# A change to a kernel

A Trainium2 kernel in Tile. Each change is traced through the code before it is run; then its result is given, and at the end why.

## The inputs

From the reference program:

~~~python
D_MODEL = 1024
BATCH = 1
SEQ = 256
DEPTH = 2
N_MIXERS = 2
EPS = 1e-6
BLOCK = 128
RET_HEADS = D_MODEL // 256
RET_DK = 256
RET_DV = 2 * RET_DK
RET_QK = RET_HEADS * RET_DK
RET_V = RET_HEADS * RET_DV
RET_IN = 2 * RET_QK + 2 * RET_V
ROPE_BASE = 10000.0
SB_HEADS = D_MODEL // 64
SB_DH = 64
SB_IN = 3 * SB_HEADS * SB_DH
D_FF = 2816
CONV_W = 3
DEPTH_2 = 1
D_MIX = D_MODEL
D_MLSTM = D_MIX // 2
D_MOBA = D_MIX - D_MLSTM
MLSTM_HEADS = 4
MLSTM_HEAD_DIM = D_MLSTM // MLSTM_HEADS
MLSTM_CHUNK = 64
CONV_WIDTH = 4
MOBA_HEADS = 8
MOBA_HEAD_DIM = D_MOBA // MOBA_HEADS
MOBA_BLOCK = 256
MOBA_TOPK = 3
MOBA_Q_CHUNK = 32
N_GROUPS = 4
EXPERTS_PER_GROUP = 8
N_EXPERTS = N_GROUPS * EXPERTS_PER_GROUP
EXPERT_TOPK = 2
D_EXPERT = 512
MOE_ROW_BLOCK = 256
IN_COLS = 4 * D_MLSTM + 2 * MLSTM_HEADS + 3 * D_MOBA
_drawn_inputs = setup_inputs
def setup_inputs(seed=0):
    out = dict(first_inputs(seed))
    for name, value in second_inputs(seed + 1).items():
        if name != "x":
            out[name + "_2"] = value
    return out
def setup_inputs(seed=0):
    import zlib
    import numpy as np
    out = dict(_drawn_inputs(seed))
    spreads = {}
    factors = {'sb_norm': 3.939,
     'b_ada_2': 3.206,
     'g_norm1_2': 8.0,
     'b_conv_2': 128.002,
     'g_mlstm_head_2': 8.0,
     'g_norm2_2': 4.693,
     'b_router_group_2': 64.0,
     'b_router_expert_2': 8.0,
     'g_final_2': 20.82}
    for name, (base, spread) in spreads.items():
        noise = np.random.default_rng([zlib.crc32(name.encode()), seed]).standard_normal(out[name].shape)
        drawn = base * np.exp(spread * noise) if base else spread * noise
        out[name] = __import__('jax').numpy.asarray(drawn.astype(out[name].dtype))
    for name, factor in factors.items():
        out[name] = (out[name] * factor).astype(out[name].dtype)
    return out
~~~

## The kernel

This version passes the check below. Parts that the changes do not touch are left out, as marked.

~~~python
import collections
import functools
import inspect
import itertools
from contextlib import ExitStack
import numpy as np
import concourse.bass as bass
import concourse.tile as tile
from concourse import mybir
F32 = mybir.dt.float32
F32R = mybir.dt.float32r
BF16 = mybir.dt.bfloat16
# ... lines 13 to 16 left out
PSUM = bass.MemoryType.PSUM
T = 256
NT = 2
D = 1024
KC = 8
EPS = 1e-6
RH = 4
FB = 22
E = 32
SL = 64
XB = 7
NEG = -1.0e30
RING = 10
SCRATCH = 1024
RING2 = 2
RING3 = 5
# ... lines 33 to 40 stand in the diff
MODS = 6, 5, 5, 6, 10
AHEAD = 6
MIXERS = [(s.split()[0], int(s.split()[1])) for s in (
    "qkm 0, filled 0, qkm 0, taps 0, gates 0, qka 0, qka 0, qkap 0, gatesp 0, vm 0, vm 0, qkmp 0, "
    "filled 0, vm 0, vm 0, ml1 0, va 0, mo1 0, va 0, va 0, va 0, ml2 0, mo2 0, qkm 1, qkm 1, taps 1, "
    "gate 0, qkmp 1, ml3 0, mo3 0, qka 1, qka 1, qkap 1, ml1 1, mo1 1, qkm 2, qkm 2, qka 2, taps 2, "
    "qkmp 2, qka 2, ml2 1, mo2 1, qkm 3, qkap 2, ml3 1, mo3 1, ml1 2, mo1 2, qkm 3, taps 3, more 0, "
    "qkmp 3, om 0, om 0, ml2 2, om 0, om 0, before 0, ml3 2, mo2 2, ml1 3, qka 3, qka 3, qkap 3, ml2 3, "
    "yT 0, flush 0, yt 0, more 0, more 0, mo3 2, yt 1, mo1 3, wout 0, yt 2, wout 0, ml3 3, mo2 3, "
# ... lines 50 to 54 left out
        self.tiles = tiles
# ... lines 56 to 63 left out
        self.st, self.i, self.q = st, i, {}
# ... lines 65 to 69 left out
class Stream:
    def __init__(self, nc, ring, split, plan):
        self.nc, self.split, self.plan = nc, split, plan
        self.slots = [(ring, "ring", RING + SLABS)] * RING
        self.at = 0
# ... lines 75 to 78 left out
        self.quarters = [(c, h) for c, (_, _, s) in enumerate(plan) if s for h in range(4)]
# ... lines 80 to 82 left out
        self.at = self.nd
# ... lines 84 to 89 left out
    def more(self, n=1):
        pool, tag, bufs = self.slots[0]
        self.extend(pool, tag, bufs, n)
    def spare(self):
        assert self.nd >= len(self.plan) and self.free > 0
        t = self.buffer()
        self.nd += 1
        self.free -= 1
        return t
# ... lines 99 to 108 left out
    def release(self, c):
        self.raw.pop(c)
# ... lines 111 to 115 left out
    def ahead(self, n, eng=None):
        while self.ns < len(self.quarters) and self.ns <= n:
# ... lines 118 to 123 left out
            if eng is None:
                self.nc.scalar.activation(hi, src, AF.Copy)
            else:
                eng.tensor_copy(hi, src)
            (eng or self.nc.vector).tensor_tensor(lo, src, hi.bitcast(F32), op=ALU.subtract)
# ... lines 129 to 132 left out
    def quarter(self, i):
        self.ahead(i if self.hold else i + AHEAD)
        self.tick()
        return self.parts.pop(i)
# ... lines 137 to 155 left out
class Body:
    COLS = {"mid": 1024, "rot": 512, "row": 768, "nat": 1024, "gain": 1024, "k2": 512, "k1": 256,
            "kr": 388}
    F32RS = {"mid", "rot", "row"}
    def __init__(self, ctx, tc, a, upto=99):
        self.tc, self.nc, self.arr, self.ctx, self.upto = tc, tc.nc, a, ctx, upto
        pool = lambda name, **k: ctx.enter_context(tc.tile_pool(name=name, bufs=1, **k))
        self.bufs, self.route_tiles = {}, {}
# ... lines 164 to 176 left out
        self.declare(self.const, gain=1)
# ... lines 178 to 180 left out
        for cls, n in (("rot", 2), ("k2", 1)):
            t = [ringp.tile([128, 2048], F32, tag="ring", name="slab", bufs=RING + SLABS) for _ in range(n)]
            self.slabs[cls] = [x[:, o:o + 512] for x in t for o in range(0, 2048, 512)][:6], itertools.count()
            self.slabs[cls, "rest"] = t[-1][:, {"rot": 1024, "k2": 0}[cls]:]
        self.st = Stream(self.nc, ringp, self.xp, self.plan())
    def plan(self):
        a, plan = self.arr, []
        def add(name, arr, idx=None, split=True):
            for i in (range(arr.shape[0]) if idx is None else idx):
                plan.append((name, arr[i], split))
        mods = itertools.product(range(4), range(KC))
        def ada(n):
            for s, kc in itertools.islice(mods, n):
                add("ada", a["ada"][s], [kc], split=False)
# ... lines 195 to 198 left out
        def ffn(l):
            for b in range(FB):
                if b:
                    add("up", a["ffn_u"][l], [b])
                if b % 2 and b > 1:
                    add("down", a["ffn_d"][l], [b // 2 - 1])
            add("down", a["ffn_d"][l], [FB // 2 - 1])
# ... lines 206 to 229 left out
        for e in range(E):
            add("gu", a["gu"][e], split=False)
            if e:
                add("dn", a["dn"][e - 1], split=False)
        add("dn", a["dn"][E - 1], split=False)
# ... lines 235 to 243 left out
    def end_phase(self):
        if self.phase_ctx is not None:
# ... lines 246 to 259 left out
    def small(self, name, n=2):
        return self.const.tile([128, n], F32, tag=f"sm{n}", name=name, bufs=12)
# ... lines 262 to 265 left out
    def banks(self, name):
        if self.psa is not None:
# ... lines 268 to 270 left out
    def accs(self, bank=None):
        return [[(bank or self.a)("acc") for _ in range(2)] for _ in range(NT)]
    def load(self, name, shape, src, eng=None, pool=None):
        t = (pool or self.const).tile(shape, F32, name=name)
        (eng or self.nc.gpsimd).dma_start(out=t, in_=src)
        return t
    def gain(self, src):
        t = self.view("gain", [128, D], "gain")
# ... lines 279 to 288 left out
    def hilo(self, hi, lo, src):
        self.nc.scalar.activation(hi, src, AF.Copy)
        self.nc.vector.tensor_tensor(lo, src, hi.bitcast(F32), op=ALU.subtract)
    def transpose4(self, src, c0, name="tr", p=None):
        p = self.w(name) if p is None else p
# ... lines 294 to 299 left out
    def natural_steps(self, name, xT, evac):
        out = [self.w("nat_ps") for _ in range(NT)]
        for g in range(4):
            hh = self.st.half(name)
            for t in range(NT):
                for k in range(2):
                    kc = g * 2 + k
# ... lines 307 to 311 left out
    def transposed(self, name, xT, outs, split=False):
        if split:
            hs = [self.st.half(name) for _ in outs]
# ... lines 315 to 325 left out
    def rows(self, name, yT, accs, first, last, gate=None, amid=None, begun=None):
# ... lines 327 to 336 left out
        st = self.st
        hs = begun or [st.half(name) for _ in yT]
        st.hold = True
# ... lines 340 to 376 left out
        st.hold = False
# ... lines 378 to 395 left out
    def rms(self, ss, r=None):
# ... lines 397 to 403 left out
    def rec(self, r, out=None):
        out = r if out is None else out
        self.nc.vector.reciprocal(out, r)
        return out
    def rstd(self, ss, out=None):
        return self.rec(self.rms(ss), out)
    def rsqrt(self, s, n, sign=False, eng=None):
        V = eng or self.nc.vector
# ... lines 412 to 517 left out
    def setup(self):
        nc, a = self.nc, self.arr
        V = nc.vector
        self.x = self.const.tile([128, NT, D], F32, name="x")
        row = self.view("nat", [128, D], "row")
# ... lines 523 to 536 left out
        one, zero = self.view("k1", [128, 128], "one")[0:1, :], self.view("k1", [128, 256], "zero").bitcast(BF16)
# ... lines 538 to 545 left out
        y, r, ss = {}, {}, {}
# ... lines 547 to 571 left out
        self.ss = {}
# ... lines 573 to 597 left out
    def retention(self, xT):
        nc = self.nc
        accs = self.accs()
# ... lines 601 to 603 left out
        for h in range(RH + 1):
# ... lines 605 to 643 left out
            ss = self.small("oss")
# ... lines 645 to 666 left out
    def ffn(self, l, xT, then=None):
        nc = self.nc
        accs = self.accs()
        pend = []
        for b in range(FB + 1):
# ... lines 672 to 684 left out
            hT = self.view("rot", [128, 2, T], "hT")
            hT = [hT[:, i, :] for i in range(2)]
# ... lines 687 to 702 left out
    def stick(self, xT):
# ... lines 704 to 713 left out
        st = {}
# ... lines 715 to 721 left out
        def v2(p):
            b = self.w("v")
            for g in range(2):
                hh = self.st.half("sb")
                for t in range(NT):
                    for k in range(4):
                        kc = g * 4 + k
# ... lines 729 to 736 left out
        def scores(p):
# ... lines 738 to 751 left out
            M = self.pair([128, 768], "row", "M")
# ... lines 753 to 799 left out
        accs = self.accs(self.w)
# ... lines 801 to 814 left out
    def entry_norm(self):
        nc = self.nc
        V = nc.vector
# ... lines 818 to 822 left out
        cols = [slice(h * 512, h * 512 + 512) for h in range(2)]
# ... lines 824 to 908 left out
    def mixers(self, xT):
# ... lines 910 to 917 left out
        small, st = self.small, self.st
        S = {}
# ... lines 920 to 925 left out
        def gates_post():
# ... lines 927 to 933 left out
            nc.scalar.activation(lf, lf, AF.Exp, scale=-1.0)
# ... lines 935 to 940 left out
        def o_evac(t, p):
            nc.scalar.activation(og[:, t, :], p, AF.Tanh, scale=0.5)
# ... lines 943 to 947 left out
        def qkm(h):
            p = S["pm", h] = self.w("qkm")
# ... lines 950 to 952 left out
        def taps(h):
            u = S["u", h] = self.view("k2", [128, 2, T], "u")
            self.conv_taps(u, S.pop(("pm", h)), [conv2[:, c * 4 + h, :] for c in range(2)], 4)
        def qkm_post(h):
            u, s = S.pop(("u", h)), {}
            def silu():
                f = s["f"] = self.view("k2", [128, 2, T], "f")
                nc.scalar.activation(f, u, AF.Tanh)
                nc.vector.scalar_tensor_tensor(f, f, 1.0, u, op0=ALU.add, op1=ALU.mult)
            def split():
                qk = S["qkm", h] = self.pair([128, 2, T], "rot", "qkm")
                self.hilo(qk[0], qk[1], s["f"])
            G = self.view("kr", [128, 386], "G")
            for t, (o, e) in enumerate(DL):
                nc.gpsimd.tensor_scalar(G[:, o:e], Cm[:, 257 - (e - o):], lf[:, t, h:h + 1], None, op0=ALU.mult)
            def G2():
                for t, o in enumerate((0, 257)):
                    g = G[:, o:o + 128]
                    nc.vector.scalar_tensor_tensor(g, self.ident, gi[:, t, h:h + 1], g, op0=ALU.mult, op1=ALU.add)
                S["G", h] = G
            st.later(G2, silu, split)
        S["scale"] = []
        def flush():
            while S["scale"]:
                S["scale"].pop(0)()
        def need(*key):
            while key not in S:
                st.tick()
            return S.pop(key)
        def qka(i):
            b = S["pa", i] = self.w("qka")
# ... lines 984 to 986 left out
        def qka_post(i):
            S["qka", i] = self.qk_split(S.pop(("pa", i)))
        def tr3(sc, late):
            p = (self.w if late else self.a)("tr3")
            for b in range(3):
                nc.tensor.transpose(p[:, b * 128:b * 128 + 128], sc[:, b * 128:b * 128 + 128], self.ident)
            r = self.view("row", [128, 2, 384], "scT")
            r = [r[:, i, :] for i in range(2)]
            self.hilo(r[0], r[1], p[:, 0:384])
            return r
        def ml1(h, late=False):
            qk, G = need("qkm", h), need("G", h)
            if late:
                p, b = [self.w("D") for _ in range(2)]
            else:
                p, b = [self.a("D") for _ in range(2)]
# ... lines 1003 to 1006 left out
            for t, (o, e) in enumerate(BL):
# ... lines 1008 to 1010 left out
            m, nm, den, em = small("m"), small("nm"), small("den"), small("em")
            for t, (o, e) in enumerate(DL):
# ... lines 1013 to 1015 left out
            rec = small("rec")
            def exps():
                for t, (o, e) in enumerate(DL):
                    nc.scalar.activation(Dm[:, o:e - 1], Dm[:, o:e - 1], AF.Exp, bias=nm[:, t:t + 1])
                nc.scalar.activation(em, nm, AF.Exp)
            def scores():
                sc = self.view("kr", [128, 384], "sc")
                for t, (o, e) in enumerate(BL):
                    d0 = DL[t][0]
                    nc.vector.scalar_tensor_tensor(sc[:, o:e], b[:, o:e], float(128 ** -0.5), Dm[:, d0:d0 + e - o],
                                                   op0=ALU.mult, op1=ALU.mult, accum_out=den[:, t:t + 1])
                nc.vector.scalar_tensor_tensor(rec, den, -1.0, den, op0=ALU.mult, op1=ALU.max)
                nc.vector.tensor_tensor(rec, rec, em, op=ALU.max)
                nc.vector.reciprocal(rec, rec)
                S["sc", h] = (sc, rec)
                flush()
            st.later(exps, scores)
        def ml2(h, late=False):
            sc, rec = need("sc", h)
            S["m", h] = (tr3(sc, late), rec)
        def ml3(h, late=False):
            scT, rec = S.pop(("m", h))
# ... lines 1038 to 1042 left out
            c = slice(h * 128, h * 128 + 128)
            s = small("hs")
            for t in range(NT):
                nc.scalar.activation(hm[:, t, c], p[:, t * 128:t * 128 + 128], AF.Square,
                                     scale=rec[:, t:t + 1], accum_out=s[:, t:t + 1])
            f = self.rsqrt(s, 128, eng=nc.gpsimd)
            nc.gpsimd.tensor_tensor(f, f, rec, op=ALU.mult)
# ... lines 1050 to 1054 left out
            def scale():
                for t in range(NT):
                    nc.vector.tensor_scalar(hm[:, t, c], hm[:, t, c], f[:, t:t + 1], None, op0=ALU.mult)
                S["hm", h] = True
            S["scale"].append(scale)
        def mo1(i, late=False):
            qk = S.pop(("qka", i))
            if late:
                bs = [self.w("S") for _ in range(2)]
            else:
                bs = [self.a("S") for _ in range(2)]
            for e in range(2):
                r = slice(64 * e, 64 * e + 64)
                for t, (o, n) in enumerate(BL):
# ... lines 1069 to 1071 left out
            m, nm, su = small("mx", 4), small("nmx", 4), small("sum", 4)
            for e in range(2):
                for t, (o, n) in enumerate(BL):
# ... lines 1075 to 1078 left out
            def exps():
                for e in range(2):
                    for t, (o, n) in enumerate(BL):
# ... lines 1082 to 1084 left out
            def sums():
                nc.vector.reciprocal(su, su)
                for e in range(2):
                    for t, (o, n) in enumerate(BL):
                        j = 2 * e + t
                        nc.vector.tensor_scalar(sm[e][:, o:n], sm[e][:, o:n], su[:, j:j + 1], None, op0=ALU.mult)
                    S["p", i, e] = sm[e]
            st.later(exps, sums)
        def mo2(i, late=False):
            for e in range(2):
                S["pT", i, e] = tr3(need("p", i, e), late)
        def mo3(i):
            o = self.w("ha")
            pT = [S.pop(("pT", i, e)) for e in range(2)]
# ... lines 1099 to 1103 left out
            for e in range(2):
                r = slice(64 * e, 64 * e + 64)
                nc.scalar.activation(ha[r, i, :], o[r, e * T:e * T + T], AF.Copy)
        def yt(i):
            S.pop(("hm", i))
# ... lines 1109 to 1113 left out
            nc.scalar.activation(hi[:, 0, :], p, AF.Copy, scale=g)
            nc.scalar.activation(hi[:, 1, :], ha[:, i, :], AF.Copy)
# ... lines 1116 to 1118 left out
        def wout(i):
            if not S.get("accs"):
                S["accs"] = self.accs()
            for j in range(2):
                st.keep = i == 1
                self.rows("mix", [[z[:, 2 * i + j, :] for z in yT]], S["accs"], i + j == 0, False)
# ... lines 1125 to 1127 left out
        def begin(k):
            if k == 0:
                S["hs"] = [st.half("mix") for _ in range(4)]
                st.hold = True
            t, h = k // 2, k % 2
            for i in range(2):
                self.mm3(S["accs"][t][h], [z[:, 4 + i, t * 128:t * 128 + 128] for z in yT],
                         S["hs"][i][h * 512:h * 512 + 512], False, False)
        to = lambda v: lambda t, p: self.hilo(v[0][:, t, :], v[1][:, t, :], p)
# ... lines 1137 to 1139 left out
        def gate(_):
            self.gate = self.view("gain", [128, D], "gate")
# ... lines 1142 to 1145 left out
        late = {i for i, (name, _) in enumerate(MIXERS) if i > MIXERS.index(("wout", 0))}
        ops = {"qkm": qkm, "taps": taps, "qkmp": qkm_post, "gates": lambda _: gates(), "gatesp": lambda _: gates_post(),
               "qka": qka, "qkap": qka_post, "filled": lambda _: self.modt and self.modt.pop(0)(),
# ... lines 1149 to 1154 left out
        for k, (name, i) in enumerate(MIXERS):
# ... lines 1156 to 1160 left out
        accs = S["accs"]
        self.open_experts()
        amid = self.router_norm()
        self.rows("mix", [[z[:, j, :] for z in yT] for j in range(4, 8)], accs, False, True, self.gate, amid, S["hs"])
    def open_experts(self):
# ... lines 1166 to 1168 left out
        mp = self.mp = self.ctx.enter_context(self.tc.tile_pool(name="mp", bufs=1, side="left"))
        del self.slabs["k2"]
        self.declare(mp, k2=2)
        self.gate2 = mp.tile([128, D], F32, name="gate2")
        nc.gpsimd.dma_start(out=self.gate2, in_=self.gates[3][512:1536].partition_broadcast(128))
        self.st.extend(mp, "ring2", RING2, RING2)
    def idle(self, n):
        p = self.w("idle")[:, 0:128]
        for _ in range(n):
            self.nc.tensor.matmul(p, self.ident, self.ident, start=True, stop=True)
    def router_consts(self):
        n = 0
        t = self.const.tile([128, 679], F32, name="early")
        for i, (src, w) in enumerate((("wr", 288), ("br", 36), ("rc", 355))):
            src = self.arr[src]
            src = src.partition_broadcast(128) if i == 1 else src
# ... lines 1185 to 1190 stand in the diff
            self.rc[n] = t[:, o:o + w]
            o += w
    def router_weights(self):
        nc = self.nc
        V = nc.vector
        A, B = self.A2, self.B2 = self.const.tile([128, KC], F32, name="A2"), self.modc[:, 24:32]
        V.scalar_tensor_tensor(A, self.modc[:, 32:40], 1.0, self.gcol[:, 1, :], op0=ALU.add, op1=ALU.mult)
        p = self.w("brp")
        for kc in range(KC):
            nc.tensor.matmul(p[:, 0:36], B[:, kc:kc + 1].to_broadcast([128, 128]), self.wr[:, kc, :],
                             start=kc == 0, stop=kc == KC - 1)
        V.tensor_tensor(self.br, self.br, p[:, 0:36], op=ALU.add)
        V.tensor_tensor(self.wr, self.wr, A[:, :, None].to_broadcast([128, KC, 36]), op=ALU.mult)
    def router_norm(self):
        nc = self.nc
        V = nc.vector
        self.norm_set, self.early = "sqrt", None
        self.rx = self.mp.tile([128, NT], F32, name="rx")
        hT, ps = {}, {}
        def waste(t, h):
            if h == 0:
                hT[t] = self.mp.tile([128, KC, 128], F32, tag=("Y", "xgp")[t], name="hx", bufs=1)
            return hT[t][:, h * 4:h * 4 + 4, :].rearrange("p j t -> p (j t)")
        def chain(t):
            yield self.rstd(self.ss[t], self.rx[:, t:t + 1])
        def tr(t, h):
            p = self.transpose4(self.x[:, t, :], h * 512, p=self.w("tr"))
            c = slice(h * 4, h * 4 + 4)
            p = p.rearrange("p (j t) -> p j t", j=4)
            nc.scalar.activation(hT[t][:, c, :], p, AF.Copy)
        def n0():
            tr(0, 0)
            tr(0, 1)
            self.add_x(1, 0, self.accs1[0], self.gate)
# ... lines 1225 to 1231 stand in the diff
            p = logits(0)
            self.add_x(1, 1, self.accs1[1], self.gate)
            r = self.rms0(self.ss[1])
            r = self.rms(self.ss[1], r)
            tr(1, 1)
            self.choose(0, p, lambda: self.rec(r, self.rx[:, 1:2]))
            p = logits(1)
            self.first = self.mp.tile([128, NT, 256], F32, tag="goh", name="goh", bufs=1)[:, :, 0:128]
            q0 = self.rank(0)
            self.table("exp")
            self.idle(I1)
            qs = self.small("q0")
            nc.scalar.activation(qs, q0[:, 0:2], AF.Copy)
# ... lines 1245 to 1254 left out
            for t, q in enumerate((q0, q1)):
# ... lines 1256 to 1261 left out
        self.last = last
        self.nh, self.chain, self.waste = lambda t, h: None, chain, waste
        return n0, lambda: None
    def rt(self, name, *shape, dt=F32):
        if name not in self.route_tiles:
            self.route_tiles[name] = self.mp.tile([128, *shape], dt, name=name)
        return self.route_tiles[name]
    def choose(self, t, p, mid=None):
        nc, rc = self.nc, self.rc
        V = nc.vector
# ... lines 1272 to 1286 left out
        V.tensor_scalar(pen[:, t, :], rc["io"][:, 0:4], gi[:, t, :], NEG, op0=ALU.not_equal, op1=ALU.mult)
# ... lines 1288 to 1293 left out
        io = rc["io"][:, 0:32]
        V.tensor_scalar(OH[0][:, t, :], io, ei[:, t, 0:1], None, op0=ALU.is_equal)
        V.scalar_tensor_tensor(M[:, t, :], io, ei[:, t, 1:2], OH[0][:, t, :], op0=ALU.is_equal, op1=ALU.add)
    def rank(self, t):
        mm, rc, M = self.nc.tensor.matmul, self.rc, self.rt("M")
        q = self.w("next")[:, 0:32]
        mm(q, rc["on"][0:1, :].to_broadcast([1, 128]), rc["first"][0:1, :], start=True, stop=False)
        if t:
            mm(q, rc["on"].to_broadcast([128, 128]), M[:, 0, :], start=False, stop=False)
        mm(q, rc["lt"], M[:, t, :], start=False, stop=True)
        return q
    def first_hot(self, t, q, eng=None):
        V = eng or self.nc.vector
        m = self.rt("first", NT, 2)
        V.tensor_scalar(m[:, t, :], self.rt("M")[:, t, 0:2], self.rx[:, t:t + 1], None, op0=ALU.mult)
        for e in range(2):
            V.tensor_scalar(self.first[:, t, e * SL:e * SL + SL], self.rc["io"][:, e * SL + 1:e * SL + SL + 1],
                            q[:, e:e + 1], m[:, t, e:e + 1], op0=ALU.is_equal, op1=ALU.mult)
    def position(self, t, q):
        V, rt = self.nc.vector, self.rt
        lim, tmp, pos = rt("lim", 32), rt("tmp", 32), rt("pos", NT, 2)
        V.tensor_scalar(rt("oh1", NT, 32)[:, t, :], self.rc["io"][:, 0:32], rt("ei")[:, t, 1:2], None, op0=ALU.is_equal)
        V.tensor_tensor(lim, q, self.rc["past"], op=ALU.is_ge)
        V.scalar_tensor_tensor(lim, lim, FAR, q, op0=ALU.mult, op1=ALU.add)
# ... lines 1318 to 1331 left out
        V, rt = self.nc.vector, self.rt
        se, d, wt = rt("se"), rt("d"), rt("wt", NT, 2)
        V.scalar_tensor_tensor(se, d, 1.0, se, op0=ALU.add, op1=ALU.mult)
        V.reciprocal(wt[:, :, 0], se)
        V.tensor_tensor(wt[:, :, 1], wt[:, :, 0], d, op=ALU.mult)
    def all_rows(self):
        b = self.view("gain", [128, 2, 2 * T], "rows")
# ... lines 1339 to 1341 left out
    def seed(self, t, engs):
        out = []
        for h, eng in enumerate(engs):
            p, x = self.a("acc"), self.x[:, t, h * 512:h * 512 + 512]
            if eng is self.nc.scalar:
                eng.activation(p, x, AF.Copy)
            else:
                eng.tensor_copy(p, x)
            out.append(p)
        return out
    def route_rest(self):
        nc, rc, rt = self.nc, self.rc, self.rt
        V = nc.vector
# ... lines 1355 to 1357 left out
        M = rt("M")
        for t in range(NT):
            nc.tensor.matmul(p, rc["on"].to_broadcast([128, 128]), M[:, t, :], start=t == 0, stop=t == NT - 1)
        cnt, nb, inc, inc2 = rt("lim"), rt("nb", 32), rt("inc", 32), rt("eb")[:, 0, :]
        V.tensor_copy(cnt, p)
        V.tensor_scalar(nb, cnt, float(SL), None, op0=ALU.is_gt)
# ... lines 1364 to 1371 left out
        V.tensor_tensor(off, inc, nb, op=ALU.subtract)
# ... lines 1373 to 1377 left out
        V.tensor_scalar(ok, pos, FAR, None, op0=ALU.is_ge)
        V.tensor_tensor(xo, xo, ei, op=ALU.subtract)
        V.scalar_tensor_tensor(xp, xo, float(SL), pos, op0=ALU.mult, op1=ALU.add)
        V.tensor_scalar(xp, xp, -(FAR + SL), None, op0=ALU.add)
        V.tensor_tensor(xp, xp, ok, op=ALU.mult)
# ... lines 1383 to 1387 left out
        V.tensor_scalar(tab[:, 0:8], tab[:, 0:8], float(E - 1), None, op0=ALU.min)
# ... lines 1389 to 1391 left out
    def spread_rows(self, r, src):
# ... lines 1393 to 1399 left out
        nc.scalar.activation(r, p, AF.Copy)
    def one_hot(self, pos, first, n):
        V = self.nc.vector
        oh = self.mp.tile([128, NT, 256], F32R, tag="goh", name="goh", bufs=1)[:, :, 0:n]
        for o in range(0, n, 128):
            m = min(128, n - o)
            pq = pos
            if first + o:
                pq = self.small("pq", 4).rearrange("p (t k) -> p t k", t=NT)
                V.tensor_scalar(pq, pos, -float(first + o), None, op0=ALU.add)
            io = self.rc["io"][:, 1:m + 1]
            for t in range(NT):
                v = self.mp.tile([128, 128], F32, tag="k2", name="goh1", bufs=2)[:, 0:m]
# ... lines 1413 to 1415 left out
    def split_x(self):
        nc = self.nc
        self.xn = [self.mp.tile([128, NT, D], F32R, name="xn" + z) for z in "hl"]
        hi, lo = self.xn
        for t in range(NT):
            r = self.rx[:, t:t + 1]
            for h in range(2):
                c = slice(h * 512, h * 512 + 512)
                nc.scalar.activation(hi[:, t, c], self.x[:, t, c], AF.Copy, scale=r)
                nc.vector.scalar_tensor_tensor(lo[:, t, c], self.x[:, t, c], r, hi[:, t, c].bitcast(F32), op0=ALU.mult,
                                               op1=ALU.subtract)
    def gather(self, oh, n, xg):
        m = 512 // n if n > 128 else 4
        for k in range(0, KC, m):
            p = self.w("xg")
            for t in range(NT):
                for i, x in enumerate(self.xn):
                    for j in range(m):
                        kc = k + j
                        self.nc.tensor.matmul(p[:, j * n:j * n + n], x[:, t, kc * 128:kc * 128 + 128], oh[:, t, :],
                                              start=t + i + j == 0, stop=t + i == 2 and j == m - 1,
                                              skip_group_check=True)
            self.gather_out(p, n, k, xg, m)
        return xg
    def gather_steps(self, oh, n):
        ps = [self.a("xg") for _ in range(2)]
        for t in range(NT):
            for h, p in enumerate(ps):
                self.gather_part(p, oh, n, h * 4, t)
                if t == NT - 1:
                    if h == 0:
                        xg = self.mp.tile([128, KC, n], F32, tag="xgp", name="xg", bufs=1)
                    self.gather_out(p, n, h * 4, xg)
                yield xg if t else None
    def gather_part(self, p, oh, n, k, t):
        for j in range(4):
            kc = k + j
            self.nc.tensor.matmul(p[:, j * n:j * n + n], self.x[:, t, kc * 128:kc * 128 + 128], oh[:, t, :],
                                  start=t + j == 0, stop=t + j == NT + 2, skip_group_check=True)
    def gather_out(self, p, n, k, xg, m=4):
        nc = self.nc
        for j in range(m):
            kc = k + j
            A, B = self.A2[:, kc:kc + 1], self.B2[:, kc:kc + 1]
            i, o = p[:, j * n:j * n + n], xg[:, kc, :]
            if k >= 4:
                nc.vector.tensor_scalar(o, i, A, B, op0=ALU.mult, op1=ALU.add)
            else:
                nc.scalar.activation(o, i, AF.Identity, scale=A, bias=B)
    def gate_up(self, xs, chunks):
        nc = self.nc
        p = self.w("gu")
        for kc in range(KC):
            raw, done = chunks(kc)
            for i in range(2):
                nc.tensor.matmul(p[64 * i:64 * i + 64, :], xs(kc), raw[:, i * 512:i * 512 + 512],
                                 start=kc == 0, stop=kc == KC - 1)
            done()
        h = self.mp.tile([128, 512], F32, tag="k2", name="h", bufs=2)
# ... lines 1475 to 1477 left out
    def h_T(self, h, hT=None):
        nc = self.nc
        p = self.w("hT")
        for j in range(4):
            nc.tensor.transpose(p[:, j * 64:j * 64 + 64], h[64:128, j * 128:j * 128 + 128],
                                self.ident[64:128, 64:128])
        return functools.partial(self.h_T_out, p, hT)
    def h_T_out(self, p, hT=None):
        nc = self.nc
        if hT is None:
            hT = self.wr.rearrange("p k e -> p (k e)")[:, 0:256].rearrange("p (j s) -> p j s", j=4)
        nc.vector.tensor_copy(hT, p[:, 0:256].rearrange("p (j s) -> p j s", j=4))
        return hT
    def down(self, hT, chunks, odd, evac, mid=None):
        nc = self.nc
        p = self.w("y")
        for c in range(4):
            if c == 2 and mid:
                then = mid()
            raw, done = chunks(c)
            for i in range(2):
                h = i ^ odd
                nc.tensor.matmul(p[64 * i:64 * i + 64, :], hT[:, c, :], raw[:, h * 512:h * 512 + 512],
                                 start=c == 0, stop=c == 3)
# ... lines 1502 to 1507 stand in the diff
        nc = self.nc
        u = self.mp.tile([128, 2 * T], F32, tag="k2", name="su", bufs=2)
        nc.vector.scalar_tensor_tensor(u, rows, idx, wts, op0=ALU.is_equal, op1=ALU.mult)
        s = self.mp.tile([128, T], F32, tag="k2", name=name, bufs=2)
        nc.vector.tensor_tensor(s, u[:, 0:T], u[:, T:], op=ALU.add)
        return s
    def slot_weight(self, idx):
        rows, wts = self.rowsb
        u = self.mp.tile([128, 2 * T], F32, tag="k2", name="su", bufs=2)
# ... lines 1517 to 1527 stand in the diff
        nc, a, tc, mp = self.nc, self.arr, self.tc, self.mp
        ow, v = [self.st.spare() for _ in range(2)]
        rows, y, xg = v[:, 0:512], v[:, 512:1024], v[:, 1024:1536].rearrange("p (k n) -> p k n", k=KC)
        hT = v[:, 1536:1792].rearrange("p (j s) -> p j s", j=4)
        n = nc.values_load(self.tabi[0:1, 8:9], min_val=0, max_val=XB)
        with tc.If(n > 0):
            with tc.For_i(0, n, 1):
                ev = nc.values_load(self.tabi[0:1, 0:1], engines=(mybir.EngineType.SP,), min_val=0, max_val=E - 1)
                def loads(src):
                    def get(c):
                        t = ow[:, c % 2 * D:c % 2 * D + D]
                        nc.sync.dma_start(out=t, in_=src[bass.ds(ev, 1), c // 2, :, c % 2 * D:c % 2 * D + D])
# ... lines 1540 to 1542 left out
                h = self.gate_up(lambda kc: xg[:, kc, :], loads(a["gu"]))
                def times_gate(parts):
                    for r, h, p in parts:
                        nc.vector.tensor_tensor(y[r, :], p, self.gate2[r, h * 512:h * 512 + 512], op=ALU.mult)
                self.down(self.h_T(h, hT)(), loads(a["dn"]), 0, times_gate)
                self.spread_rows(rows, self.xpos)
                s = self.scatter_rows(self.rc["xslot"], rows, self.rowsb[1], "Sx")
                for t in range(NT):
                    for j in range(2):
                        r = slice(64 * j, 64 * j + 64)
                        nc.tensor.matmul(accs[t][j], s[r, t * 128:t * 128 + 128], y[r, :], start=False, stop=False,
                                         skip_group_check=True)
                nc.vector.tensor_scalar(self.xpos, self.xpos, float(SL), None, op0=ALU.subtract)
                t8 = mp.tile([128, 8], I32, tag="t8", name="t8", bufs=1)
                nc.vector.tensor_copy(t8[:, 0:7], self.tabi[:, 1:8])
                nc.vector.tensor_copy(self.tabi[:, 0:7], t8[:, 0:7])
    def experts(self):
        nc, a, st, mp = self.nc, self.arr, self.st, self.mp
        self.last()
# ... lines 1562 to 1565 left out
        S, W, Y, xg, oh, hs, hTs = {}, {}, {}, {}, {}, {}, {}
        def stream(name):
            def get(c):
                if c % 2 == 0:
                    now[0] = st.chunk(name)
                    return now[0][1][:, 0:D], lambda: None
                i, raw = now[0]
                return raw[:, D:], lambda: st.release(i)
            now = [None]
            return get
        last_of = {q: min(q + q % 2, E // 2 - 1) for q in range(E // 2)}
        xs = self.x.rearrange("p t d -> p (t d)")
        def hot(q):
            oh[q] = self.one_hot(pos, q * 128, 128 * (last_of[q] + 1 - q))
        def gather(q):
            n = 128 * (last_of[q] + 1 - q)
            v = self.gather(oh.pop(q), n, xs[:, 0:KC * n].rearrange("p (k n) -> p k n", k=KC))
            for i in range(q, last_of[q] + 1):
                xg[i] = v[:, :, (i - q) * 128:(i - q) * 128 + 128]
        def slots(f, p):
            return [f(self.rc["slot"][:, j * 16 + p:j * 16 + p + 1]) for j in range(2)]
        def dn(e, mid=None):
# ... lines 1588 to 1594 stand in the diff
                    f = mp.tile([128, 512], F32, tag="k2", name="y", bufs=2)
                    nc.vector.scalar_tensor_tensor(f[r, :], p, W[e // 2][h][r, :],
                                                   self.gate2[r, h * 512:h * 512 + 512], op0=ALU.mult, op1=ALU.mult)
                    fs.append(f)
                for (r, h, _), f in zip(parts, fs):
                    self.hilo(hi[r, h, :], lo[r, h, :], f[r, :])
# ... lines 1601 to 1612 stand in the diff
            q, odd, last = e // 2, e % 2, e == E - 1
            if odd:
                W[q] = slots(self.slot_weight, q)
            turns = odd and not last and last_of[q] == q
            if turns and e != OVER:
                hot(q + 1)
# ... lines 1619 to 1628 stand in the diff
                    sc(q - 1)
# ... lines 1630 to 1639 stand in the diff
                self.all_rows()
                turn()()
            if turns:
# ... lines 1643 to 1664 stand in the diff
                if h == 0:
# ... lines 1666 to 1682 stand in the diff
        self.mod, self.gates, self.modt, self.mods = {}, {}, [], self.ada_steps()
        self.ada(1)
        self.retention(xT)
        if self.upto == 1:
            return self.dump()
        xT = self.boundary(1)
        self.table("silu")
        self.gain_next = self.gain(a["sb_norm"][0])
# ... lines 1691 to 1694 left out
        self.sbc = self.slabs["k2"][0][0].rearrange("p (a b) -> p a b", a=4)
# ... lines 1696 to 1700 left out
        self.gain_next = self.gain(a["ffn_norm"][1])
# ... lines 1702 to 1709 left out
        self.gain_next = self.gain(a["final_norm"])
# ... lines 1711 to 1732 left out
def _lay(inputs):
# ... lines 1734 to 1790 left out
    o["gu"] = np.stack([g("w_expert_gate_2")[0].reshape(E, 4, 2, 128, 512),
                        g("w_expert_up_2")[0].reshape(E, 4, 2, 128, 512)], 3).transpose(0, 1, 4, 2, 3, 5)
    o["gu"] = c(o["gu"].reshape(E, 4, 128, 2048))
    o["dn"] = c(g("w_expert_down_2")[0].reshape(E, 2, 2, 128, 1024).transpose(0, 1, 3, 2, 4).reshape(E, 2, 128, 2048))
    w = np.concatenate([g("w_router_group_2")[0], g("w_router_expert_2")[0]], 1)
    o["wr"] = c(w.reshape(8, 128, 36).transpose(1, 0, 2))
    o["br"] = np.concatenate([g("b_router_group_2")[0], g("b_router_expert_2")[0]])
    i, j = np.arange(128)[:, None], np.arange(128)[None, :]
    first = 1 + SL * np.arange(E)[None, :] + 0 * i
    p16 = 1 + np.arange(16)[None, :] * 128
    o["rc"] = np.concatenate([np.arange(129)[None, :] + 0 * i, first, first + SL, p16 + i, p16 + (i + 64) % 128,
                              1 + i % 64, i < j, np.ones((128, 1))], 1).astype(f)
    one, zero = np.ones((128, 1)), np.zeros((128, 1))
# ... lines 1804 to 1814 left out
    for h in range(RH):
        for kt, (off, q0) in enumerate(((0, 0), (256, 128))):
# ... lines 1817 to 1822 left out
def kernel(**inputs):
# ... lines 1824 to 1829 left out
    args["out"] = nc.dram_tensor("out", (T, D), F32, kind="ExternalOutput").ap()
# ... lines 1831 to 1834 left out
~~~

## The check

Each version is built for the chip and then run in the instruction-level simulator with its race detector on. The run must end, and the outputs must be finite and agree with the reference within bounds. A version can fail by a data race, a semaphore race, a deadlock, NaN or inf, wrong values, a read of memory that it has not written, or a refusal by the build. The simulator fills memory that was never written with NaN and refuses most reads of bytes that still belong to an earlier tile. Tile gives a tile its slot at its first write; tiles of one tag take their slots in the order in which the code first writes them, while other ready work may be reordered; a deadlock over slots is found when the kernel is built.

## Change 1, to the kernel above

~~~diff
--- before.py
+++ after.py
@@ -33,8 +33,7 @@
 SLABS = 3
 FAR = 4096.0
 WARM = 4
-I1 = 4
-I2 = 7
+I1 = 8
 OVER = E - 3
 FILL = 1, 3
 NSPLIT = 7
@@ -1185,6 +1184,7 @@
             v = t[:, n:n + w]
             self.nc.sync.dma_start(out=v.rearrange("p (k e) -> p k e", k=KC) if i == 0 else v, in_=src)
             n += w
+        self.consts = t
         self.wr, self.br = t[:, 0:288].rearrange("p (k e) -> p k e", k=KC), t[:, 288:324]
         self.rc, o = {}, 324
         for n, w in (("io", 129), ("first", 32), ("past", 32), ("slot", 32), ("xslot", 1), ("lt", 128), ("on", 1)):
@@ -1225,7 +1225,8 @@
         def logits(t):
             p = self.w("logits")
             for kc in range(KC):
-                nc.tensor.matmul(p[:, 0:36], hT[t][:, kc, :], self.wr[:, kc, :], start=kc == 0, stop=kc == KC - 1)
+                nc.tensor.matmul(p[:, 0:128], hT[t][:, kc, :], self.consts[:, kc * 36:kc * 36 + 128], start=kc == 0,
+                                 stop=kc == KC - 1)
             return p
         def last():
             tr(1, 0)
@@ -1502,6 +1503,8 @@
             done()
         if mid:
             then()
+        if evac is None:
+            return p
         rows = [slice(64 * i, 64 * i + 64) for i in (odd, 1 - odd)]
         evac([(r, h, p[r, :]) for h, r in enumerate(rows)])
     def scatter_rows(self, idx, rows, wts, name):
@@ -1517,11 +1520,11 @@
         w = self.mp.tile([128, 1], F32, tag="ws", name="ws", bufs=4)
         self.nc.vector.scalar_tensor_tensor(u, rows, idx, wts, op0=ALU.is_equal, op1=ALU.mult, accum_out=w)
         return w
-    def slot_rows(self, idx):
+    def slot_rows(self, idx, s=None):
         V, rows = self.nc.vector, self.rowsb[0]
         v = self.mp.tile([128, T], F32, tag="k2", name="sv", bufs=2)
         V.tensor_scalar(v, rows[:, T:], idx, None, op0=ALU.is_equal)
-        s = self.mp.tile([128, T], F32R, tag="S", name="S", bufs=2)
+        s = self.mp.tile([128, T], F32R, tag="S", name="S", bufs=2) if s is None else s
         V.scalar_tensor_tensor(s, rows[:, 0:T], idx, v, op0=ALU.is_equal, op1=ALU.add)
         return s
     def overflow(self, accs):
@@ -1588,7 +1591,14 @@
             o = e % 2
             if not o:
                 Y[e // 2] = [mp.tile([128, 2, 512], F32R, tag=n, name="Y" + x, bufs=1) for n, x in (("Y", "h"), ("xgp", "l"))]
+                if e == E - 2:
+                    for y in Y[e // 2]:
+                        for j in range(2):
+                            r = slice(64 - 64 * j, 128 - 64 * j)
+                            nc.gpsimd.tensor_scalar(y[r, j, :], self.gate2[r, 0:512], 0.0, None, op0=ALU.mult)
             hi, lo = Y[e // 2]
+            if e == E - 1:
+                return self.down(hTs.pop(e), stream("dn"), o, None)
             def evac(parts):
                 fs = []
                 for r, h, p in parts:
@@ -1601,12 +1611,20 @@
             self.down(hTs.pop(e), stream("dn"), o, evac, mid)
         def sc(p):
             ys, ss = Y.pop(p), S.pop(p)
-            last = p == E // 2 - 1
+            for y in ys:
+                for t, j in itertools.product(range(NT), range(2)):
+                    nc.tensor.matmul(accs[t][j], ss[j][:, t * 128:t * 128 + 128], y[:, j, :], start=False, stop=False,
+                                     skip_group_check=True)
+        def sc_last(p):
+            f = mp.tile([128, 512], F32, tag="k2", name="y", bufs=2)
+            nc.vector.scalar_tensor_tensor(f, p, wl, spare[:, 0:512], op0=ALU.mult, op1=ALU.mult)
+            ys = [spare_r[:, i * 512:i * 512 + 512] for i in range(2)]
+            self.hilo(ys[0], ys[1], f)
             for i, y in enumerate(ys):
-                for a, b in itertools.product(range(2), range(2)):
-                    t, j = (a, b) if i else (b, a)
-                    nc.tensor.matmul(accs[t][j], ss[j][:, t * 128:t * 128 + 128], y[:, j, :], start=False,
-                                     stop=last and i == 1, skip_group_check=True)
+                for t, j in itertools.product(range(NT), range(2)):
+                    nc.tensor.matmul(accs[t][j], sl[j][:, t * 128:t * 128 + 128], y, start=False, stop=i == 1,
+                                     skip_group_check=True)
+        rc = self.rc
         accs, xg[0] = self.sums, self.xg0
         rest = self.route_rest()
         for e in range(E):
@@ -1619,10 +1637,17 @@
             hs[e] = self.gate_up(lambda kc: xg[q][:, kc, odd * SL:odd * SL + SL], stream("gu"))
             if last:
                 self.table("sqrt")
+                wl = self.small("wl", 2)[:, 0:1]
+                for i in range(2):
+                    r = slice(64 * i, 64 * i + 64)
+                    nc.gpsimd.tensor_copy(wl[r, :], W[q][1 - i][r, :])
             def turn():
-                f = self.h_T(hs.pop(e))
+                f = self.h_T(hs.pop(e), hTl if last else None)
+                if last:
+                    hTs[e] = f()
                 def then(e=e):
-                    hTs[e] = f()
+                    if e not in hTs:
+                        hTs[e] = f()
                 return then
             if odd:
                 if e > 1:
@@ -1630,10 +1655,23 @@
                 if e == OVER:
                     gain = st.spare()
                     nc.sync.dma_start(out=gain[:, 0:D], in_=a["g_final"].partition_broadcast(128))
-                    hTs[e] = self.h_T(hs.pop(e), gain[:, D:D + 256].rearrange("p (j s) -> p j s", j=4))()
+                    spare = st.spare()
+                    hTl = spare[:, 1536:1792].rearrange("p (j s) -> p j s", j=4)
+                    hTs[e] = self.h_T(hs.pop(e), hTl)()
                     self.overflow(accs)
+                    for i in range(2):
+                        r = slice(64 * i, 64 * i + 64)
+                        nc.scalar.activation(spare[r, 0:512], self.gate2[r, 512 - 512 * i:1024 - 512 * i], AF.Copy)
                     hot(q + 1)
                 S[q] = slots(self.slot_rows, q)
+                if last:
+                    spare_r = st.spare().bitcast(F32R)
+                    sl = [spare_r[:, 1024 + j * T:1024 + j * T + T] for j in range(2)]
+                    for j in range(2):
+                        idx, r = self.small("il")[:, 0:1], slice(64 - 64 * j, 128 - 64 * j)
+                        nc.gpsimd.memset(idx, -1.0)
+                        nc.gpsimd.tensor_copy(idx[r, :], rc["slot"][r, j * 16 + q:j * 16 + q + 1])
+                        self.slot_rows(idx, sl[j])
             if e:
                 dn(e - 1, turn if e in hs else None)
             else:
@@ -1643,22 +1681,22 @@
                 gather(q + 1)
             if e > 1:
                 next(rest, None)
-        dn(E - 1)
-        self.idle(I2)
+        p = dn(E - 1)
         sc(E // 2 - 1)
+        sc_last(p)
         V = nc.vector
         ss, r = [[self.small(n) for _ in range(NT)] for n in ("ss", "r")]
         cols = [slice(h * 512, h * 512 + 512) for h in range(2)]
         def times_gain(t, h):
             V.tensor_tensor(self.x[:, t, cols[h]], accs[t][h], gain[:, cols[h]], op=ALU.mult)
-        def times_r(t, h, act=False):
+        def times_r(t, h, eng):
             y = self.x[:, t, cols[h]]
-            if act:
-                nc.scalar.activation(y, y, AF.Copy, scale=r[t])
+            if eng is nc.scalar:
+                eng.activation(y, y, AF.Copy, scale=r[t])
             else:
-                V.tensor_scalar(y, y, r[t], None, op0=ALU.mult)
-        def out(t, h):
-            nc.sync.dma_start(out=a["out"][t * 128:t * 128 + 128, cols[h]], in_=self.x[:, t, cols[h]])
+                eng.tensor_scalar(y, y, r[t], None, op0=ALU.mult)
+        def out(t, h, eng):
+            eng.dma_start(out=a["out"][t * 128:t * 128 + 128, cols[h]], in_=self.x[:, t, cols[h]])
         for t in range(NT):
             for h in range(2):
                 nc.scalar.activation(self.x[:, t, cols[h]], accs[t][h], AF.Square, accum_out=ss[t][:, h:h + 1])
@@ -1666,17 +1704,16 @@
                     r[t] = self.rms0(ss[t])
                 times_gain(t, h)
             r[t] = self.rms(ss[t], r[t])
+            self.rec(r[t])
             if t == 0:
-                self.rec(r[0])
-                times_r(0, 0)
-                out(0, 0)
-        times_r(0, 1, True)
-        out(0, 1)
-        self.rec(r[1])
-        times_r(1, 0, True)
-        out(1, 0)
-        times_r(1, 1)
-        out(1, 1)
+                for h in range(2):
+                    times_r(0, h, nc.gpsimd)
+        times_r(1, 1, V)
+        times_r(1, 0, nc.scalar)
+        out(1, 0, nc.scalar)
+        out(0, 0, nc.sync)
+        out(1, 1, nc.sync)
+        out(0, 1, nc.sync)
     def run(self):
         nc, a = self.nc, self.arr
         xT = self.setup()
~~~

### Trace

**1. The hunks, in order.**
- a. `I1` goes from 4 to 8; `I2` is removed.
- b. `self.consts = t` names the [128, 679] fp32 tile `early`.
- c. `logits` writes 128 PSUM columns and reads `consts[:, kc*36:kc*36+128]`.
- d. `down` returns its PSUM tile when `evac is None`.
- e. `slot_rows` accepts a destination `s`.
- f. `dn`: at e = 30 GpSimd writes zeros into half of both `Y[15]` tiles (tags `Y`, `xgp`, float32r); at e = 31 no evacuation.
- g. `sc` loses `stop`; the new `sc_last` uses tag `k2`, `wl`, `spare`, `spare_r`, `sl`.
- h. At e = 31: `wl` (tag `sm2`) is copied from `W[15]` (tag `ws`); `turn` evacuates into `hTl` at once.
- i. At e = 29: a second `st.spare()`, holding `hTl` and a swapped `gate2` copy. At e = 31: a third spare viewed as float32r, `sl`, `idx`.
- j. Tail: `idle(I2)` goes; two of the scalings and one output DMA change engine.

**2. Hunks a to c.** The only printed use of `I2`, `self.idle(I2)`, is removed with it. For kc = 7 the moving operand is columns 252:380 of 679, in bounds. Three DMAs fill 288 + 36 + 355 = 679 columns, so every byte read is written. Output columns 0:36 receive `consts[:, kc*36:kc*36+36]`, which is `wr[:, kc, :]`. Columns 36:128 receive finite products; the lines of `choose` that read `p` are left out. The 128 columns fit one bank, and `start=kc == 0` opens the group. `h_T_out` overwrites `wr` only in the expert loop, after `logits`.

**3. Are three spares available?** Before the change: `gain`, then `ow, v` in `overflow`, three calls. After: `gain`, `spare`, `ow`, `v` at e = 29 and `spare_r` at e = 31, five calls. `spare` asserts `self.nd >= len(self.plan) and self.free > 0`. The first condition already held at e = 29. By then only `dn` 28 to 31 (8 chunks) and `gu` 30, 31 (8 chunks) remain unconsumed, 16 buffers. `stream` calls `st.release(i)` after each odd chunk half, so buffers come back through e = 30 and 31, which covers `spare_r`. For the fourth call at e = 29, the lines that set `free` (75 to 115) are left out; `RING`, `RING2`, `RING3` and `more` cannot be summed to a certain total. The question stays open.

**4. The `hT` buffers.** At e = 29, `h_T(hs.pop(e), hTl)()` writes `spare[:, 1536:1792]`; `hs` no longer holds 29, so `dn(28, None)` runs. At e = 30, `dn(29, turn)` reads `hTl`, and `then` puts expert 30 into the `wr` view. At e = 31, `dn(30, turn)` reads the `wr` view for c = 0..3; at c = 2 `turn` writes expert 31 into `hTl`, a different tile, so c = 2, 3 still read expert 30. `dn` popped 30, not 31, so `e not in hTs` is false and `then` does nothing. `dn(31)` pops `hTl`. The readers of expert 29 in `hTl` were traced earlier, and Tile orders the overwrite behind them.

**5. Row layout of pair 15.** For e = 30, odd = 0: `rows` gives h = 0 on 0:64 and h = 1 on 64:128. The zero writes use `slice(64 - 64 * j, 128 - 64 * j)`: j = 0 rows 64:128, j = 1 rows 0:64, exactly the complement. Both tiles are fully written before `sc(15)`. The source `gate2[r, 0:512]` is DMA-written SBUF and starts on the same partition as the output; finite times 0.0 is zero. GpSimd touches only SBUF here. Each Q7 core reads and writes its own partitions, so no cross-core read arises.

**6. `sc_last` values.** For e = 31, `h = i ^ odd`: `p[0:64]` holds output half 1, `p[64:128]` half 0.
- Gate: `spare[0:64, 0:512]` = `gate2[:, 512:1024]`, `spare[64:128]` = `gate2[:, 0:512]`; both match.
- Weight: `wl[0:64]` = `W[15][1]`, `wl[64:128]` = `W[15][0]`, the same pairing as `W[e // 2][h][r, :]` in `evac`.
- Slots: `rc["slot"]` column 15 is `p16 + i`; rows 64:128 are the slots of expert 31. Column 31 is `p16 + (i + 64) % 128`; rows 0:64 give the same slots. `sl[0]` keeps rows 64:128, `sl[1]` rows 0:64.
- Other rows carry −1.0. Positions come from `first = 1 + SL * ...`, optionally plus `FAR`, so neither `is_equal` matches and those rows are zero.

`accs[t][0]` thus gains half 0 only, `accs[t][1]` half 1 only. `stop=i == 1` falls on the last write to each accumulator. No `start` is added, so the written-bits stay as they were.

**7. Operands of `sc_last`.** The `scalar_tensor_tensor` has one PSUM tensor, one SBUF tensor and an SBUF scalar; the Trainium skill, page "PSUM — Partial Sum Buffer", allows one PSUM tensor input per VectorE instruction. The two SBUF operands start at partition 0. `ys` occupy `spare_r[:, 0:1024]`, `sl` 1024:1536; no overlap. Both are written under the float32r view by ScalarE and VectorE before the matmuls read them. Whether a view cast over an fp32 ring tile is accepted as a float32r matmul operand the Trainium skill does not say. `p` comes from `self.w("y")`; `sc(15)` allocates no bank between `dn(31)` and its read.

**8. Slot waits.**
- `ws`, 4 slots: `W[15]` takes the slots of `W[13]`, last read in `dn(27)`. The copies to `wl` follow the writes.
- `k2`, 2 slots, first-write order at e = 31: `su`, `su`, `h31`, `sv` ×2 for `S[15]`, `sv` ×2 for `sl`, then two `y`. `h31` lives until the transposes in `dn(30)`. The four `sv` tiles can rotate through the other slot, each freed by the next VectorE instruction. The first two did so in the passing version; the added two write to `spare_r` and wait on no `S` slot. The two `y` tiles are live together, after `h31` is released.
- GpSimd queue: `wl` copies, `idx` writes, then the zero writes, which wait for tags `Y` and `xgp`. Those are freed by `sc(14)`, traced under `if odd` before `S[q]`. `sc(14)` needs nothing from later GpSimd work, so no cycle forms.
- `sm2`, 12 slots: three added tiles; `wl` lives to `sc_last`, and `ss` is first written after it.

**9. `idx` on GpSimd.** The memset covers 128 partitions; the copy overwrites 64 of them on the cores that own them, and reads the constant tile. Tile tracks the write-after-write and the VectorE read. `spare[:, 0:512]` is written outside the `tc.If`, so it exists when n = 0.

**10. Tail.** `rec(r[t])` now runs once per t, before each use. All four (t, h) blocks get `times_gain`, one `times_r` and one DMA. GpSimd scales SBUF `x` by an SBUF scalar. `nc.scalar.dma_start` is a plain fp32 copy without cast. The square's write to `x` is replaced by `times_gain` as before. The removed `idle` carried no data dependency.

**11. Weighing.** No printed line yields a race, an unwritten read or a wrong value. Two build refusals remain possible: the assert on the fourth spare at e = 29, and the float32r view of a ring tile; both rest on unseen lines. The riskiest new access is the full-partition read of `Y[15]` in `sc(15)` without expert 31's evacuation, closed by `nc.gpsimd.tensor_scalar(y[r, j, :], self.gate2[r, 0:512], 0.0, None, op0=ALU.mult)`. The forecast is a pass.

Verdict before the run: it passes the check (chance of passing: 62 in 100).

### Result

The version passed the check.

## Why change 1 passed

A near version failed with a data race:

~~~text
PsumBankConflict: PSUM bank conflict (core 0): PE WRITE(acc_10318) and the earlier PE WRITE(acc_10318) both use PSUM bank 5, partitions 0-31, and nothing orders them: the earlier instruction is PE instruction #7112 and engine PE is only synchronized with PE instructions through #7107. PSUM collision: two Tensor Engine matmuls from different row tiles (stationary operands at SBUF partitions 0 and 64, tiling mode 64x128) write the same PSUM bank quadrant (partitions 0-127 and 0-127) without ordering. The PE array runs different row tiles of one tiling mode concurrently; on trn2 this is NRT error 1004 (PSUM_COLLISION) at 4 or more fp32 columns per matmul and silently wrong sums at 1-2 columns.
[cut]
~~~

From that version to this one (the hunks that bear on the fault; one other is left out):

~~~diff
--- before.py
+++ after.py
@@ -1521,9 +1521,9 @@
         self.nc.vector.scalar_tensor_tensor(u, rows, idx, wts, op0=ALU.is_equal, op1=ALU.mult, accum_out=w)
         return w
-    def slot_rows(self, idx):
+    def slot_rows(self, idx, s=None):
         V, rows = self.nc.vector, self.rowsb[0]
         v = self.mp.tile([128, T], F32, tag="k2", name="sv", bufs=2)
         V.tensor_scalar(v, rows[:, T:], idx, None, op0=ALU.is_equal)
-        s = self.mp.tile([128, T], F32R, tag="S", name="S", bufs=2)
+        s = self.mp.tile([128, T], F32R, tag="S", name="S", bufs=2) if s is None else s
         V.scalar_tensor_tensor(s, rows[:, 0:T], idx, v, op0=ALU.is_equal, op1=ALU.add)
         return s
@@ -1592,4 +1592,9 @@
             if not o:
                 Y[e // 2] = [mp.tile([128, 2, 512], F32R, tag=n, name="Y" + x, bufs=1) for n, x in (("Y", "h"), ("xgp", "l"))]
+                if e == E - 2:
+                    for y in Y[e // 2]:
+                        for j in range(2):
+                            r = slice(64 - 64 * j, 128 - 64 * j)
+                            nc.gpsimd.tensor_scalar(y[r, j, :], self.gate2[r, 0:512], 0.0, None, op0=ALU.mult)
             hi, lo = Y[e // 2]
             if e == E - 1:
@@ -1607,22 +1612,18 @@
         def sc(p):
             ys, ss = Y.pop(p), S.pop(p)
-            last = p == E // 2 - 1
-            for i, y in enumerate(ys):
+            for y in ys:
                 for t, j in itertools.product(range(NT), range(2)):
-                    r = slice(64 * j, 64 * j + 64) if last else slice(0, 128)
-                    nc.tensor.matmul(accs[t][j], ss[j][r, t * 128:t * 128 + 128], y[r, j, :], start=False, stop=False,
+                    nc.tensor.matmul(accs[t][j], ss[j][:, t * 128:t * 128 + 128], y[:, j, :], start=False, stop=False,
                                      skip_group_check=True)
-            return ss
-        def sc_last(p, ss):
+        def sc_last(p):
             f = mp.tile([128, 512], F32, tag="k2", name="y", bufs=2)
             nc.vector.scalar_tensor_tensor(f, p, wl, spare[:, 0:512], op0=ALU.mult, op1=ALU.mult)
-            ys = st.spare().bitcast(F32R)
-            ys = [ys[:, i * 512:i * 512 + 512] for i in range(2)]
+            ys = [spare_r[:, i * 512:i * 512 + 512] for i in range(2)]
             self.hilo(ys[0], ys[1], f)
             for i, y in enumerate(ys):
                 for t, j in itertools.product(range(NT), range(2)):
-                    r = slice(64 - 64 * j, 128 - 64 * j)
-                    nc.tensor.matmul(accs[t][j], ss[j][r, t * 128:t * 128 + 128], y[r, :], start=False, stop=i == 1,
+                    nc.tensor.matmul(accs[t][j], sl[j][:, t * 128:t * 128 + 128], y, start=False, stop=i == 1,
                                      skip_group_check=True)
+        rc = self.rc
         accs, xg[0] = self.sums, self.xg0
         rest = self.route_rest()
@@ -1664,4 +1665,12 @@
                     hot(q + 1)
                 S[q] = slots(self.slot_rows, q)
+                if last:
+                    spare_r = st.spare().bitcast(F32R)
+                    sl = [spare_r[:, 1024 + j * T:1024 + j * T + T] for j in range(2)]
+                    for j in range(2):
+                        idx, r = self.small("il")[:, 0:1], slice(64 - 64 * j, 128 - 64 * j)
+                        nc.gpsimd.memset(idx, -1.0)
+                        nc.gpsimd.tensor_copy(idx[r, :], rc["slot"][r, j * 16 + q:j * 16 + q + 1])
+                        self.slot_rows(idx, sl[j])
             if e:
                 dn(e - 1, turn if e in hs else None)
~~~

The weak point is the scatter of the last expert pair into the four `accs` banks. In the near version `sc` wrote `accs[t][j]` from rows `slice(64 * j, 64 * j + 64)`, and `sc_last` wrote the same tile from `slice(64 - 64 * j, 128 - 64 * j)`. Each bank thus took 64-row matmuls from partition 0 and from partition 64. This matches the message: two writes to `acc_10318`, bank 5, tiling mode 64x128. Of the printed 64-row writers of `accs[t][j]`, only `sc_last` takes the other row tile, so one matmul of the pair comes from it.

The rule comes from the message and from the Trainium skill, page "PSUM — Partial Sum Buffer", which agree: different row tiles of one tiling mode must not write one bank quadrant unordered.

Here `ss[j][:, t * 128:t * 128 + 128]` and `sl[j][:, t * 128:t * 128 + 128]` span all 128 partitions, so no row tiles arise. Two additions keep the sums right. The `tensor_scalar(y[r, j, :], self.gate2[r, 0:512], 0.0, ...)` zeroes the rows expert 31 no longer fills. The `memset(idx, -1.0)` leaves the other 64 rows of `sl[j]` zero.

`overflow` keeps 64-row writes, protected because its bank `j` always takes rows from `64 * j`. On a chip: not run.

The trace in hindsight. Steps 5 and 6 decided it: the zeroed complement and the −1.0 rows. No step tested `accs` for row-tile collisions, the near version's fault.

Step 9 is false in "on the cores that own them". Cores count from the operand's start partition, so for j = 0 cores 0 to 3 overwrite rows 64:128, which the memset wrote with cores 4 to 7. Order there needs a wait, which Tile adds for the write-after-write that it tracks. Step 5's "its own partitions" errs likewise, harmlessly: the source is DMA-written.

The result settles the five `spare` calls and the build's acceptance of the float32r view. Steps 2 (`choose`), 3, 6 (positions) and 8 (`gate_up` tiles) rested on left-out lines.

To carry over. When a change narrows accumulating matmuls to 64 rows, list for each PSUM bank the start partitions of the stationary operands that write it; two row tiles of one tiling mode on one bank quadrant need an explicit order. When full 128-row operands are used instead, check that the unused rows are written and contribute zero.
